# A change to a kernel

A Trainium2 kernel in Tile. Each change is traced through the code before it is run; then its result is given, and at the end why.

## The inputs

From the reference program:

~~~python
D_MODEL = 2048
BATCH = 1
SEQ = 256
DEPTH = 1
CTX_LEN = 256
GRID_W = 64
Q_BLOCK = 128
ROPE_THETA = 10000.0
NORM_EPS = 1e-6
MLA_HEADS = 8
MLA_Q_LORA = 768
MLA_KV_LORA = 512
MLA_NOPE = 128
MLA_ROPE = 64
MLA_V = 128
GQA_HEADS = 8
GQA_KV_HEADS = 2
GQA_HEAD_DIM = 128
D_FF = 5632
CONV_W = 3
N_BRANCH = 2
KV_COLS = MLA_KV_LORA + MLA_ROPE + 2 * GQA_KV_HEADS * GQA_HEAD_DIM
Q_COLS = MLA_Q_LORA + GQA_HEADS * GQA_HEAD_DIM
GATE_COLS = N_BRANCH * D_MODEL
IN_COLS = KV_COLS + Q_COLS + GATE_COLS
KV_SPLITS = [MLA_KV_LORA, MLA_KV_LORA + MLA_ROPE, MLA_KV_LORA + MLA_ROPE + GQA_KV_HEADS * GQA_HEAD_DIM]
kernel_name = "hybrid_mla_gqa_convffn_dit_prefix"
_drawn_inputs = setup_inputs
def setup_inputs(seed: int = 0) -> dict:
    key = jax.random.key(seed)
    ks = jax.random.split(key, 24)
    f32 = jnp.float32
    def nrm(k, shape, scale):
        return jax.random.normal(k, shape, f32) * scale
    def gain(k, shape):
        return 1.0 + 0.01 * jax.random.normal(k, shape, f32)
    L, D = DEPTH, D_MODEL
    return {
        "x": nrm(ks[0], (BATCH, SEQ, D), 1.0),
        "c": nrm(ks[1], (BATCH, D), 1.0),
        "ctx": nrm(ks[2], (BATCH, CTX_LEN, D), 1.0),
        "c_ctx": nrm(ks[3], (D,), 0.5),
        "w_ada": nrm(ks[4], (L, D, 6 * D), 0.5 * D ** -0.5),
        "b_ada": nrm(ks[5], (L, 6 * D), 0.01),
        "norm1_g": gain(ks[6], (L, D)),
        "w_in": nrm(ks[7], (L, D, IN_COLS), D ** -0.5),
        "mla_q_norm_g": gain(ks[8], (L, MLA_Q_LORA)),
        "w_q_up": nrm(ks[9], (L, MLA_Q_LORA, MLA_HEADS * (MLA_NOPE + MLA_ROPE)), MLA_Q_LORA ** -0.5),
        "mla_kv_norm_g": gain(ks[10], (L, MLA_KV_LORA)),
        "w_kv_up": nrm(ks[11], (L, MLA_KV_LORA, MLA_HEADS * (MLA_NOPE + MLA_V)), MLA_KV_LORA ** -0.5),
        "gqa_q_norm_g": gain(ks[12], (L, GQA_HEAD_DIM)),
        "gqa_k_norm_g": gain(ks[13], (L, GQA_HEAD_DIM)),
        "w_br_a": nrm(ks[14], (L, MLA_HEADS * MLA_V, D), (MLA_HEADS * MLA_V) ** -0.5),
        "w_br_b": nrm(ks[15], (L, GQA_HEADS * GQA_HEAD_DIM, D), (GQA_HEADS * GQA_HEAD_DIM) ** -0.5),
        "w_out": nrm(ks[16], (L, D, D), D ** -0.5),
        "norm2_g": gain(ks[17], (L, D)),
        "w_up": nrm(ks[18], (L, D, 2 * D_FF), D ** -0.5),
        "conv_w": nrm(ks[19], (L, CONV_W, 2 * D_FF), CONV_W ** -0.5),
        "conv_b": nrm(ks[20], (L, 2 * D_FF), 0.01),
        "w_down": nrm(ks[21], (L, D_FF, D), D_FF ** -0.5),
        "final_norm_g": gain(ks[22], (D,)),
    }
def setup_inputs(seed=0):
    import zlib
    import numpy as np
    out = dict(_drawn_inputs(seed))
    spreads = {}
    factors = {'ctx': 4.397,
     'c_ctx': 3.467,
     'b_ada': 6.384,
     'norm1_g': 8.0,
     'mla_q_norm_g': 8.0,
     'w_q_up': 4.285,
     'mla_kv_norm_g': 8.0,
     'gqa_q_norm_g': 8.0,
     'gqa_k_norm_g': 8.0,
     'norm2_g': 8.0,
     'conv_b': 8.0,
     'final_norm_g': 5.664}
    for name, (base, spread) in spreads.items():
        noise = np.random.default_rng([zlib.crc32(name.encode()), seed]).standard_normal(out[name].shape)
        drawn = base * np.exp(spread * noise) if base else spread * noise
        out[name] = __import__('jax').numpy.asarray(drawn.astype(out[name].dtype))
    for name, factor in factors.items():
        out[name] = (out[name] * factor).astype(out[name].dtype)
    return out
~~~

## The kernel

This version passes the check below. Parts that the changes do not touch are left out, as marked.

~~~python
from contextlib import ExitStack
import numpy as np
import concourse.bass as bass
import concourse.tile as tile
from concourse import mybir
from concourse.masks import make_identity
F32 = mybir.dt.float32
F32R = mybir.dt.float32r
AF = mybir.ActivationFunctionType
ALU = mybir.AluOpType
AX = mybir.AxisListType
ENG = mybir.EngineType
P = 128
D = 2048
KT = D // P
T = 256
NTOK = 512
CQ0, QB0, GA0 = 1088, 1856, 2880
FF = 5632
FT = FF // P
H = 8
EPS = 1e-6
TAIL = 3
CHUNKS = (2, 3, 3, 4, 4)
def free(ap):
    n = 1
    for s in ap.shape[1:]:
        n *= s
    return n
class Pace:
    def __init__(self):
        self.pe = 0.0
        self.left = {"dve": 0.0, "act": 0.0, "dma": 0.0}
        self.lanes = []
        self.busy = False
    def tensor(self, us):
        self.pe += us
        for k in self.left:
            self.left[k] = max(0.0, self.left[k] - us)
    def add(self, gen, after=0.0, limit=2.0, dma=1e9, prio=1):
        lane = [gen, self.pe + after, limit, dma, prio]
        self.lanes.append(lane)
        self.lanes.sort(key=lambda x: x[4])
        return gen
    def limit(self, gen, limit):
        for lane in self.lanes:
            if lane[0] is gen:
                lane[2] = limit
# ... lines 49 to 63 left out
    def step(self, lane):
        d = next(lane[0], None)
        if d is None:
            self.lanes.remove(lane)
        else:
            lane[1] = self.pe + d
        return True
    def run(self, gen):
        for _ in gen:
            self.tick()
    def finish(self, *gens):
        gens = list(gens)
        self.lanes = [x for x in self.lanes if not any(x[0] is g for g in gens)]
        while gens:
            gens = [g for g in gens if next(g, None) is not None]
    def settle(self, keep=()):
        for lane in list(self.lanes):
            if not any(lane[0] is k for k in keep):
                self.finish(lane[0])
class Engine:
    def __init__(self, eng, pace, key):
        self.eng, self.pace, self.key = eng, pace, key
# ... lines 86 to 101 left out
def build(tc, a):
    with ExitStack() as es:
        es.enter_context(tc.manual_schedule(engines={ENG.PE}))
        _build(tc, tc.nc, es, a)
def _build(tc, nc, es, a):
    pace = Pace()
    PE, POOL = nc.tensor, nc.gpsimd
    ACT, DVE = Engine(nc.scalar, pace, "act"), Engine(nc.vector, pace, "dve")
    run, finish = pace.run, pace.finish
    big = es.enter_context(tc.tile_pool(name="big", bufs=1))
    ring = es.enter_context(tc.tile_pool(name="ring", bufs=4))
    units = es.enter_context(tc.tile_pool(name="units", bufs=3))
    cst = es.enter_context(tc.tile_pool(name="cst", bufs=1))
    tmp = es.enter_context(tc.tile_pool(name="tmp", bufs=3))
    psum = es.enter_context(tc.tile_pool(name="psum", bufs=8, space=bass.MemoryType.PSUM))
    def bank():
        return psum.tile([P, 512], F32, tag="bank", name="bank")
    def slot(tag, shape, dt=F32):
        return big.tile(shape, dt, tag=tag, name=f"s{tag}")
    def small(n, tag="st", bufs=8):
        return tmp.tile([P, n], F32, tag=tag, name=tag, bufs=bufs)
    def scratch(shape, dt=F32):
        return tmp.tile(shape, dt, tag="P", name="scratch", bufs=4)
    def load(src, shape):
        r = ring.tile(shape, F32, tag="raw", name="raw")
        nc.sync.dma_start(r, src)
        pace.left["dma"] += free(r) * P * 4 / 357e3
        return r
    def hi_lo(hi, lo, src):
        ACT.copy(hi, src)
        DVE.tensor_sub(lo, src, hi.bitcast(F32))
    def split(src, shape):
        h = units.tile(shape, F32R, tag="hi", name="hi")
        l = units.tile(shape, F32R, tag="lo", name="lo")
        hi_lo(h, l, src)
        return h, l
    ready = []
    def prepare(n):
        while len(ready) < n:
            u = next(stream, None)
            if u is None:
                break
            ready.append(u)
    def take(ahead=None):
        prepare(1 + (AHEAD if ahead is None else ahead))
        return ready.pop(0)
    def mm(out, lhsT, rhs, start, stop):
        n = free(rhs)
        pace.tensor(n * 0.417e-3 if rhs.dtype == F32R else max(n, 256) * 1.67e-3)
        PE.matmul(out, lhsT, rhs, start=start, stop=stop, skip_group_check=True)
    def mm3(out, lh, ll, rh, rl, first, last):
        mm(out, lh, rh, first, False)
        mm(out, lh, rl, False, False)
        mm(out, ll, rh, False, last)
    def transpose(out, src, n=P):
        pace.tensor(0.11)
        PE.transpose(out, src, ident[:n, :n])
    def flat(ap):
        return ap.rearrange("p a b -> p (a b)")
    mhalf = cst.tile([P, 16], F32, name="mhalf")
    DVE.memset(mhalf, -0.5)
    warm = cst.tile([P, 1], F32, name="warm")
    ACT.activation(warm, mhalf[:, 0:1], AF.Exp)
    ident = cst.tile([P, P], F32, name="ident")
    make_identity(nc, ident)
    ones = cst.tile([P, P], F32, name="ones")
    POOL.memset(ones, 1.0)
    cs = cst.tile([P, 16, 32], F32, name="cs")
    POOL.memset(cs, 0.0)
    def rstd(out, sums, n, cnt, extra=None):
        m = small(8)
        DVE.tensor_scalar(out=m[:, :n], in0=sums, scalar1=1.0 / cnt, scalar2=EPS, op0=ALU.mult, op1=ALU.add)
        POOL.tensor_tensor(out=out, in0=m[:, :n], in1=mhalf[:, :n], op=ALU.pow)
        if extra is not None:
            DVE.tensor_scalar(out=out, in0=out, scalar1=extra, scalar2=None, op0=ALU.mult)
    xin = [slot(g, [P, D]) for g in ("ZC0", "K2", "G2", "G3")]
    def load_tokens(cnd):
        src = a["ctx"][0] if cnd else a["x"][0]
        for t in range(2):
            nc.sync.dma_start(xin[2 * cnd + t], src[t * P:(t + 1) * P, :])
    load_tokens(0)
    craw = tmp.tile([P, 2, 16], F32, tag="craw", bufs=1, name="craw")
    nc.sync.dma_start(craw[:, 0, :], a["c"][0].rearrange("(p j) -> p j", j=16))
    nc.sync.dma_start(craw[:, 1, :], a["c_ctx"].rearrange("(p j) -> p j", j=16))
    def silu_c():
        ex = tmp.tile([P, 2, 16], F32, tag="cex", bufs=1, name="cex")
        ACT.activation(ex, craw, AF.Exp, scale=-1.0)
        DVE.tensor_scalar(out=ex, in0=ex, scalar1=1.0, scalar2=None, op0=ALU.add)
        DVE.reciprocal(ex, ex)
        DVE.tensor_mul(cs.rearrange("p j c -> p c j")[:, 0:2, :], craw, ex)
    rows = slot("ZC1", [P, P])
    vec = cst.tile([P, 5, P], F32, name="vec")
# ... lines 194 to 203 left out
    def turn_vectors(i, n, src):
        ps = bank()
        for j in range(n):
            transpose(ps[:, j * P:(j + 1) * P], src[:, j * P:(j + 1) * P])
        DVE.tensor_copy(vec[:, i:i + n, :], ps[:, :n * P].rearrange("p (a b) -> p a b", b=P))
# ... lines 209 to 212 left out
    tabA = cst.tile([P, 2, 2, 64], F32, name="tabA")
# ... lines 214 to 239 left out
    def norm_tokens(cnd):
        rb = cst.tile([P, T], F32, name=f"rb{cnd}") if False else scratch([P, T])
        rr = []
        def spread(t, ss):
            r = small(1)
            rstd(r, ss, 1, D)
            rt = tmp.tile([P, P], F32, tag="rr", name="rr", bufs=2)
            DVE.tensor_copy(rt, r.broadcast_to([P, P]))
            rr.append(rt)
        for t in range(2):
# ... lines 250 to 253 left out
            else:
                s4 = small(4)
                for i in range(4):
                    ACT.activation(scratch([P, 512]), xin[2 + t][:, i * 512:(i + 1) * 512], AF.Square,
                                   accum_out=s4[:, i:i + 1])
                    yield 0.0
                DVE.reduce_sum(ss, s4, axis=AX.X)
            spread(t, ss)
        def turn(k2):
            ps = bank()
            for k in range(2):
                for t in range(2):
                    transpose(ps[:, (2 * k + t) * P:(2 * k + t + 1) * P],
                              xin[2 * cnd + t][:, (k2 + k) * P:(k2 + k + 1) * P])
            return k2, ps
        def scale(k2, ps):
            DVE.tensor_mul(xn[k2 // 4][:, k2 % 4:k2 % 4 + 2, cnd * T:(cnd + 1) * T],
                           ps.rearrange("p (k t) -> p k t", t=T), rb[:, None, :].broadcast_to([P, 2, T]))
# ... lines 272 to 292 left out
    def gemv_chunk(ci):
# ... lines 294 to 296 left out
        ps = bank()
        for j0 in range(0, 16, jn):
# ... lines 299 to 307 left out
            yield
        sb = scratch([P, 512])
        ACT.copy(sb[:, :cols], ps[:, :cols])
        tp = bank().rearrange("p (k c) -> p k c", c=P)
        for k in range(nk):
            transpose(tp[:, k, :], sb[:, k * P:(k + 1) * P])
        md = tmp.tile([P, 2, 4, 2], F32, tag="md", bufs=3, name="md")
# ... lines 315 to 338 left out
    s2col = cst.tile([P, KT], F32, name="s2col")
    a2col = cst.tile([P, KT], F32, name="a2col")
    gb = {}
    ada_done = set()
    def ada_rest():
        for vname, v, gslot in (("sh2", 3, None), ("sc2", 4, None), ("g2", 5, "K1")):
            for sec in range(2):
# ... lines 346 to 348 left out
                acc = tmp.tile([P, 1024], F32, tag="acc", bufs=1, name="acc")
# ... lines 350 to 360 left out
                if gslot is None:
                    ps = bank()
                    for g in range(2):
                        mm(ps[32 * g:32 * g + 32, :], ones[:, 0:32], acc[:, g * 512:(g + 1) * 512], True, True)
                    sb = scratch([P, 512])
                    ACT.copy(sb[0:64, :], ps[0:64, :])
                    yield 1.5
# ... lines 368 to 378 left out
                else:
                    if sec == 0:
                        gb[vname] = slot(gslot, [P, D])
                    for g in range(2):
                        c = slice(g * 512, (g + 1) * 512)
                        br = tmp.tile([1, 512], F32, tag="P", name="br", bufs=4)
# ... lines 385 to 398 left out
    sel = cst.tile([P, 2, P], F32, name="sel")
# ... lines 400 to 402 left out
    def gate1_sums():
        sums = tmp.tile([P, 1024], F32, tag="acc", bufs=1, name="sums")
# ... lines 405 to 418 left out
    def gate1_rows():
        gb["g1"] = slot("K1", [P, D])
        for n in range(4):
            br = tmp.tile([1, 512], F32, tag="P", name="br", bufs=4)
            nc.sync.dma_start(br, a["b_ada"][0:1, 2 * D + n * 512:2 * D + (n + 1) * 512])
            ps = bank()
            mm(ps, sel[:, n % 2, :], gb["sums"][:, (n // 2) * 512:(n // 2 + 1) * 512], True, False)
            mm(ps, ones[0:1, :], br, False, True)
            ACT.copy(gb["g1"][:, n * 512:(n + 1) * 512], ps)
            yield 1.0
# ... lines 429 to 431 left out
    def evac(key, first, pairs):
        def steps():
            for dst, ps in pairs:
                if first:
                    ACT.copy(dst, ps)
                else:
                    DVE.tensor_add(dst, ps, dst)
                yield 0.0
        if key in evacs:
            finish(evacs[key])
        evacs[key] = pace.add(steps(), limit=LIM_EVAC, prio=0)
    def w_rows(kt0, kn, c0, cn):
        return w_in[kt0 * P:(kt0 + kn) * P, c0:c0 + cn].rearrange("(k p) c -> p k c", p=P)
    def group_T(ps, w, mov, first, last):
        wh, wl = w
        mh, ml = mov
        for n in range(wh.shape[1] // P):
            mm3(ps[n // 2][:, (n % 2) * T:(n % 2 + 1) * T], wh[:, n * P:(n + 1) * P], wl[:, n * P:(n + 1) * P],
                mh, ml, first and n % 2 == 0, last)
    def zk(zt, k):
        return zt[:, 0, k, :], zt[:, 1, k, :]
    def halves(nk):
        return [(k0, min(2, nk - k0)) for k0 in range(0, nk, 2)]
    def block_a(ci):
        kt0, nk, z = starts[ci], CHUNKS[ci], zs[ci]
        if ci == 0:
            acc["kv"] = [slot(f"K0{n}", [P, NTOK]) for n in range(4)]
            acc["pe"] = cst.tile([64, NTOK], F32, name="acc_pe")
        ps = [bank() for _ in range(5)]
# ... lines 461 to 474 left out
        ps = [bank() for _ in range(4)]
# ... lines 476 to 485 left out
    def block_c(ci):
        kt0, nk, z = starts[ci], CHUNKS[ci], zs[ci]
        if ci == 0:
            acc["cq"] = slot("K1", [P, 6, T])
        ps = [bank() for _ in range(3)]
        for kk in range(nk):
            group_T(ps, take(), zk(z[0], kk), kk == 0, kk == nk - 1)
            yield
        evac("c", ci == 0, [(flat(acc["cq"][:, 2 * n:2 * n + 2, :]), ps[n]) for n in range(3)])
# ... lines 495 to 498 left out
        ps = [bank() for _ in range(4)]
# ... lines 500 to 511 left out
    def gview(i, n):
        return flat(gates[i][:, 2 * n:2 * n + 2, :])
    def block_g(cis, g):
        if cis[0] == 0:
            gates[g] = slot(f"G{g}", [P, 8, T])
        ps = [bank() for _ in range(4)]
        ks = [(ci, k) for ci in cis for k in range(CHUNKS[ci])]
        for i, (ci, k) in enumerate(ks):
            group_T(ps, take(), zk(zs[ci][0], k), i == 0, i == len(ks) - 1)
            yield
        evac(f"g{g}", cis[0] == 0, [(gview(g, n), ps[n]) for n in range(4)])
    def order(ci):
        if ci == nch - 1:
            return "bdca"
        o = ORDER0 if ci == 0 else ORDERM
        return "".join(x for x in o if x in "abcd") if ci == nch - 2 else o
    def rows2(w, nk, c0, cn, kt0=0):
        for k0, kn in halves(nk):
            r = load(w[(kt0 + k0) * P:(kt0 + k0 + kn) * P, c0:c0 + cn].rearrange("(k p) c -> p k c", p=P), [P, kn, cn])
            for k in range(kn):
                yield split(r[:, k, :], [P, cn])
    def weights():
        def wb(ci):
            r = load(w_rows(starts[ci], CHUNKS[ci], 576, 512), [P, CHUNKS[ci], 512])
            for k0, kn in halves(CHUNKS[ci]):
                yield split(r[:, k0:k0 + kn, :], [P, kn, 512])
        def win(ci, c0, cn):
            return rows2(w_in, CHUNKS[ci], c0, cn, starts[ci])
# ... lines 540 to 570 left out
    def lane_next(ci, gap):
        for _ in gemv_chunk(ci):
            yield gap
        for cnd in range(2):
            yield from make_z(ci, cnd)
    with tc.manual_schedule(engines={ENG.DVE, ENG.Activation}):
        g0 = gemv_chunk(0)
        for i, _ in enumerate(norm_tokens(0)):
            if i == 3:
                next(g0)
        turn_vectors(0, 1, rows)
        for _ in g0:
            pass
        for _ in make_z(0, 0):
            pass
    def lane_ctx():
        yield from norm_tokens(1)
        yield from make_z(0, 1)
    for ci in range(nch - 1):
        nxt = lane_next(ci + 1, (GAP0, GAP1, GAP2, GAP3)[ci])
        lc = None
        if ci > 0:
            pace.add(nxt, limit=NXT_LIM)
        if ci == REST_CI:
            pace.add(rest, after=REST_AFTER, limit=REST_LIM, dma=REST_DMA, prio=9)
        if ci == 2:
            pace.add(lane_tables(), after=5.0, limit=1.0, prio=8)
        for i, b in enumerate(order(ci)):
            if ci == 0 and i == CTX_AT:
                load_tokens(1)
                lc = pace.add(lane_ctx(), after=CTX_AFTER, limit=CTX_LIM, prio=0)
                pace.add(nxt, limit=NXT_LIM0)
            if lc is not None and b in "ab":
                finish(lc)
                lc = None
            run(block_g([ci], int(b)) if b in "0123" else {"a": block_a, "b": block_b, "c": block_c, "d": block_d}[b](ci))
        finish(nxt)
    last = nch - 1
    zo, zl_ = f"ZL{nch % 2}", f"ZL{last % 2}"
    run(block_b(last))
    run(block_d(last))
    pace.settle([rest])
    def rope(dst, src, cc, ssn, heads, q, tA, tB):
        d = 4 * q
        DVE.tensor_mul(tA.rearrange("p (h d) -> p h d", d=d), src.rearrange("p (h d) -> p h d", d=d),
                       cc.unsqueeze(1).broadcast_to([P, heads, d]))
        sv = src.rearrange("p (h x y q) -> p h x y q", x=2, y=2, q=q)
        tv = tB.rearrange("p (h x y q) -> p h x y q", x=2, y=2, q=q)
        nv = ssn.rearrange("p (x y q) -> p x y q", x=2, y=2)
        for y in range(2):
            DVE.tensor_mul(tv[:, :, :, y, :], sv[:, :, :, 1 - y, :],
                           nv[:, :, y, :].unsqueeze(1).broadcast_to([P, heads, 2, q]))
        DVE.tensor_add(dst, tA, tB)
    ssq = cst.tile([P, 2, 8], F32, name="ssq")
    rq = cst.tile([P, 2, 8], F32, name="rq")
    B = {}
    def head_squares(src, out):
        junk = tmp.tile([P, P], F32, tag="junk", bufs=2, name="junk")
        ACT.activation(junk, src, AF.Square, accum_out=out)
    def prep_b():
        kb, qb = acc["b"], acc["qb"]
        vb = slot("X3", [P, 2, 4, 2 * P], F32R)
        v_raw, kn = kb[:, :, 256:512], kb[:, :, 0:256]
        ssk, rk = small(8), small(8)
        for t in range(4):
            for h in range(2):
                head_squares(kn[:, t, h * P:(h + 1) * P], ssk[:, 2 * t + h:2 * t + h + 1])
            yield 0.0
        rstd(rk, ssk, 8, P)
        for t in range(2):
            for h in range(H):
                head_squares(qb[:, t, h * P:(h + 1) * P], ssq[:, t, h:h + 1])
                if h % 4 == 3:
                    yield 0.0
            rstd(rq[:, t, :], ssq[:, t, :], 8, P, float(P) ** -0.5)
        for t in range(4):
            k4 = kn[:, t, :].rearrange("p (h d) -> p h d", d=P)
            DVE.tensor_mul(k4, k4, rk[:, 2 * t:2 * t + 2].unsqueeze(2).broadcast_to([P, 2, P]))
            if t < 2:
                rt = scratch([P, 2, 256])
                rope(kn[:, t, :], kn[:, t, :], tabG[:, 1, 0, t, :], tabG[:, 1, 1, t, :], 2, 32, rt[:, 0, :], rt[:, 1, :])
            else:
                DVE.tensor_mul(k4, k4, gqk[:, 1, :].unsqueeze(1).broadcast_to([P, 2, P]))
            yield 0.0
        kbT = slot("X2", [P, 2, 2, NTOK], F32R)
        qbh = slot("X0", [P, 4, 512], F32R)
        qbl = slot("X1", [P, 4, 512], F32R)
        B.update(vb=vb, kT=kbT, qh=qbh, ql=qbl)
        def q_rope(t, h4):
            v = qb[:, t, h4 * 512:(h4 + 1) * 512]
            rope(v, v, tabG[:, 0, 0, t, :], tabG[:, 0, 1, t, :], 4, 32, scratch([P, 512]), scratch([P, 512]))
        def q_turn(h2):
            ps = bank()
            for h in range(2):
                for t in range(2):
                    transpose(ps[:, (2 * h + t) * P:(2 * h + t + 1) * P],
                              qb[:, t, (2 * h2 + h) * P:(2 * h2 + h + 1) * P])
            hi_lo(qbh[:, h2, :], qbl[:, h2, :], ps)
        q_rope(0, 0)
        yield 0.0
        for h in range(2):
            ps = bank()
            for t in range(4):
                transpose(ps[:, t * P:(t + 1) * P], kn[:, t, h * P:(h + 1) * P])
            hi_lo(kbT[:, 0, h, :], kbT[:, 1, h, :], ps)
            yield 0.0
        q_rope(1, 0)
        yield 0.0
        hi_lo(vb[:, 0], vb[:, 1], v_raw)
        yield 1.0
        q_turn(0)
        yield 0.0
        q_rope(0, 1)
        yield 0.0
        q_turn(1)
        yield 0.0
        q_rope(1, 1)
        yield 2.0
        q_turn(2)
        yield 0.0
        q_turn(3)
        yield 0.0
    exps = []
    def attn_head(passes, scale, v, oh, ol, ptag):
        pp = []
        for t in range(2):
            s = bank()
            ops = passes(t)
            for i, (l, r) in enumerate(ops):
                mm(s, l, r, i == 0, i == len(ops) - 1)
            mx, nb, sm, rc = small(1), small(1), small(1), small(1)
            DVE.reduce_max(mx, s, axis=AX.X)
            DVE.tensor_scalar(out=nb, in0=mx, scalar1=scale(t), scalar2=-1.0, op0=ALU.mult, op1=ALU.mult)
            p = scratch([P, NTOK])
            exps.append(ACT.activation(p, s, AF.Exp, bias=nb, scale=scale(t), accum_out=sm))
            DVE.reciprocal(rc, sm)
            ACT.activation(p, p, AF.Copy, scale=rc)
            pp.append(p)
            if t == 0:
                yield 0.0
        yield ATT1
        ptp = [bank(), bank()]
        for t in range(2):
            for kb in range(4):
                transpose(ptp[kb // 2][:, (kb % 2) * T + t * P:(kb % 2) * T + (t + 1) * P],
                          pp[t][:, kb * P:(kb + 1) * P])
        pt = slot(ptag, [P, 2, 4, T], F32R)
        for b in range(2):
            hi_lo(flat(pt[:, 0, 2 * b:2 * b + 2, :]), flat(pt[:, 1, 2 * b:2 * b + 2, :]), ptp[b])
        yield ATT2
        o = bank()
        for kb in range(4):
            vh, vl = v(kb)
            mm3(o[:, :T], vh, vl, pt[:, 0, kb, :], pt[:, 1, kb, :], kb == 0, kb == 3)
        ACT.copy(oh, o[:, :T])
        if ol is not None:
            DVE.tensor_sub(ol, o[:, :T], oh.bitcast(F32))
        yield 0.0
    def head_b(h):
        hk = h // 4
        if h == 0:
            B["o"] = slot("Y0", [P, H, T])
        ob = B["o"]
        kbT, qbh, qbl, vb = B["kT"], B["qh"], B["ql"], B["vb"]
        kh, kl = kbT[:, 0, hk, :], kbT[:, 1, hk, :]
        def passes(t):
            c = slice((h % 2) * T + t * P, (h % 2) * T + (t + 1) * P)
            qh, ql = qbh[:, h // 2, c], qbl[:, h // 2, c]
            return [(qh, kh), (qh, kl), (ql, kh)]
        return attn_head(passes, lambda t: rq[:, t, h:h + 1],
                         lambda kb: (vb[:, 0, kb, hk * P:(hk + 1) * P], vb[:, 1, kb, hk * P:(hk + 1) * P]),
                         ob[:, h, :], None, f"K{2 + h % 2}")
    rqa = cst.tile([P, 2], F32, name="rqa")
    kpp = cst.tile([P, 2, NTOK], F32R, name="kpp")
    A = {}
    def squares(blocks, out):
        ACT.activation(out, blocks[0], AF.Square)
        for b in blocks[1:]:
            s = scratch([P, NTOK])
            ACT.activation(s, b, AF.Square)
            DVE.tensor_add(out, out, s)
            yield 0.0
    def prep_cq():
        cq = acc["cq"]
        sq = scratch([P, NTOK])
        yield from squares([flat(cq[:, 2 * i:2 * i + 2, :]) for i in range(3)], sq)
        yield 2.0
        ps = bank()
        for t in range(2):
            for i in range(2):
                mm(ps[:, t:t + 1], sq[:, i * T + t * P:i * T + (t + 1) * P], ones[:, 0:1], t + i == 0, i == 1)
        rstd(rqa, ps[:, 0:2], 2, 768, float(192) ** -0.5)
        qh = slot("ZC0", [P, 6, T], F32R)
        ql = slot("ZC1", [P, 6, T], F32R)
        for n in range(6):
            ACT.activation(qh[:, n, :], cq[:, n, :], AF.Copy, scale=qng[:, n:n + 1])
            DVE.scalar_tensor_tensor(out=ql[:, n, :], in0=cq[:, n, :], scalar=qng[:, n:n + 1],
                                     in1=qh[:, n, :].bitcast(F32), op0=ALU.mult, op1=ALU.subtract)
            if n % 2:
                yield 0.0
        A["qh"], A["ql"] = qh, ql
    def prep_kpe():
        ps = bank().rearrange("p (t d) -> p t d", d=P)
        for t in range(4):
            transpose(ps[:, t, 0:64], acc["pe"][:, t * P:(t + 1) * P], 64)
        kr = tmp.tile([P, 4, 64], F32, tag="kr", bufs=1, name="kr")
        DVE.tensor_copy(kr, ps[:, :, 0:64])
        yield 0.0
        t1 = tmp.tile([P, 2, 64], F32, tag="kt1", bufs=1, name="kt1")
        for t in range(2):
            rope(kr[:, t, :], kr[:, t, :], tabA[:, 0, t, :], tabA[:, 1, t, :], 1, 16, t1[:, 0, :], t1[:, 1, :])
        yield 0.0
        ph, pl = scratch([P, 4, P]), scratch([P, 4, P])
        for i in range(2):
            DVE.tensor_copy(ph[:, :, 64 * i:64 * i + 64].bitcast(F32R), kr)
        POOL.memset(pl[:, :, 64:128], 0.0)
        DVE.tensor_sub(pl[:, :, 0:64], kr, ph[:, :, 0:64])
        yield 2.5
        for i, s in enumerate((ph, pl)):
            ps = bank()
            for t in range(4):
                transpose(ps[:, t * P:(t + 1) * P], s[:, t, :])
            ACT.copy(kpp[:, i, :], ps)
            yield 0.0
    def prep_ckv():
        kv = acc["kv"]
        sq = scratch([P, NTOK])
        yield from squares(kv, sq)
        yield 2.0
        ps = bank()
        for t in range(4):
            mm(ps[:, t:t + 1], sq[:, t * P:(t + 1) * P], ones[:, 0:1], t == 0, True)
        r = small(4)
        rstd(r, ps[:, 0:4], 4, 512)
        yield 1.8
        rbp = bank()
        for t in range(4):
            rr = tmp.tile([P, P], F32, tag="rr", name="rr", bufs=2)
            DVE.tensor_copy(rr, r[:, t:t + 1].broadcast_to([P, P]))
            mm(rbp[:, t * P:(t + 1) * P], rr, ident, t == 0, True)
        rb = scratch([P, NTOK])
        ACT.copy(rb, rbp)
        yield 0.5
        kh, kl = slot("K1", [P, 4, NTOK], F32R), []
        for n in range(4):
            y = scratch([P, NTOK])
            DVE.scalar_tensor_tensor(out=y, in0=kv[n], scalar=kvg[:, n:n + 1],
                                     in1=rb, op0=ALU.mult, op1=ALU.mult)
            kl.append(slot(f"K0{n}", [P, NTOK], F32R))
            hi_lo(kh[:, n, :], kl[n], y)
            yield 0.0
        A["kh"], A["kl"] = kh, kl
    def lane_heads_b(par):
        for h in range(par, H, 2):
            yield from head_b(h)
    def lane_latents():
        yield from prep_cq()
        yield from prep_ckv()
        yield from prep_kpe()
    pace.limit(rest, REST_LIM_B)
    lb = pace.add(prep_b(), limit=1.2)
    run(block_c(last))
    run(block_a(last))
    finish(evacs["a"], evacs["c"])
    lh = [lane_heads_b(i) for i in range(2)]
    ll = lane_latents()
    for g in range(4):
        run(block_g([last - 1, last], g))
        if g == 0:
            finish(lb)
            for i in range(2):
                pace.add(lh[i], after=4.0 * i, limit=LIM_ATT)
            pace.add(ll, limit=LIM_LAT, prio=3)
    finish(ll)
    def q_up(u):
        cqh, cql = A["qh"], A["ql"]
        ps = [bank() for _ in range(2)]
        pq = bank()
        for kt in range(6):
            wh, wl = take()
            for hh in range(4):
                c = slice(hh * 192, hh * 192 + P)
                mm3(ps[hh // 2][:, (hh % 2) * T:(hh % 2 + 1) * T], wh[:, c], wl[:, c], cqh[:, kt, :], cql[:, kt, :],
                    kt == 0 and hh % 2 == 0, kt == 5)
            vh = wh.rearrange("p (h c) -> p h c", c=192)[:, :, P:192]
            vl = wl.rearrange("p (h c) -> p h c", c=192)[:, :, P:192]
            for t in range(2):
                c = slice(t * P, (t + 1) * P)
                mm3(pq[:, t * T:(t + 1) * T], cqh[:, kt, c], cql[:, kt, c], vh, vl, kt == 0 and t == 0, kt == 5)
            yield
        A[u] = ps, pq
    def lane_q(u):
        ps, pq = A[u]
        if u == 0:
            A.update(nh=slot("X0", [P, 4, 512], F32R), nl=slot("X1", [P, 4, 512], F32R), qpk=slot("X2", [P, 2, H, P]),
                     p=slot("X3", [P, 4, 512], F32R))
        qpk, qp = A["qpk"], A["p"]
        for n in range(2):
            hi_lo(A["nh"][:, 2 * u + n, :], A["nl"][:, 2 * u + n, :], ps[n])
            yield 0.0
        tA, tB = scratch([P, 512]), scratch([P, 512])
        for t in range(2):
            c = slice(t * T, (t + 1) * T)
            rope(tA[:, c], pq[:, c], tabA[:, 0, t, :], tabA[:, 1, t, :], 4, 16, tA[:, c], tB[:, c])
            yield 0.0
        qv = tA.rearrange("p (t h d) -> p t h d", t=2, d=64)
        qk = qpk[:, :, 4 * u:4 * u + 4, :]
        for t in range(2):
            DVE.tensor_copy(qk[:, t, :, 0:64].bitcast(F32R), qv[:, t])
            DVE.tensor_sub(qk[:, t, :, 64:128], qv[:, t], qk[:, t, :, 0:64])
        yield 1.5
        for h2 in range(2 * u, 2 * u + 2):
            pt = bank()
            for h in range(2):
                for t in range(2):
                    transpose(pt[:, (2 * h + t) * P:(2 * h + t + 1) * P], qpk[:, t, 2 * h2 + h, :])
            ACT.copy(qp[:, h2, :], pt)
            yield 0.0
    pace.limit(rest, REST_LIM_Q)
    run(q_up(0))
    finish(*lh)
    lq = [pace.add(lane_q(0), limit=3.0, prio=0)]
    run(q_up(1))
    finish(lq[0])
    lq.append(pace.add(lane_q(1), limit=3.0, prio=0))
    def branch(oh, ol, done, before=None):
        for g in range(2):
            ps = [bank() for _ in range(4)]
            for h in range(H):
                if before is not None and h == 6 and g == 0:
                    before()
                group_T(ps, take(), (oh[:, h, :], ol[:, h, :]), h == 0, h == H - 1)
                yield
            def end(g=g, ps=ps):
                for n in range(4):
                    done(g, n, ps[n])
                    yield 0.0
            pace.add(end(), limit=LIM_EVAC, prio=0)
    obh = slot(zl_, [P, H, T], F32R)
    obl = slot(zo, [P, H, T], F32R)
    for h in range(H):
        hi_lo(obh[:, h, :], obl[:, h, :], B["o"][:, h, :])
    def lane_sigmoid():
        for g in (2, 3, 0, 1):
            for n in range(4):
                with tc.issue_after(exps[7 * 2 + 1].ins):
                    ACT.activation(gview(g, n), gview(g, n), AF.Sigmoid)
                yield 0.0
    ls = pace.add(lane_sigmoid(), limit=1.0)
    run(branch(obh, obl, lambda g, n, ps: DVE.tensor_mul(gview(2 + g, n), ps, gview(2 + g, n)),
               lambda: finish(ls)))
    finish(lq[1])
    oah = slot(zl_, [P, H, T], F32R)
    oal = slot("X2", [P, H, T], F32R)
    ckh, ckl = A["kh"], A["kl"]
    qnh, qnl, qp = A["nh"], A["nl"], A["p"]
    def kv_pair(pr):
        pk = [bank() for _ in range(2)]
        pv = [bank() for _ in range(2)]
        for u in range(2):
            wh, wl = take()
            for k in range(2):
                kt = 2 * u + k
                for h in range(2):
                    c = slice(h * 256, h * 256 + P)
                    mm3(pk[h], wh[:, k, c], wl[:, k, c], ckh[:, kt, :], ckl[kt], kt == 0, kt == 3)
                yield
                vh = wh[:, k, :].rearrange("p (h c) -> p h c", c=256)[:, :, P:256]
                vl = wl[:, k, :].rearrange("p (h c) -> p h c", c=256)[:, :, P:256]
                for t in range(4):
                    c = slice(t * P, (t + 1) * P)
                    mm3(pv[t // 2][:, (t % 2) * T:(t % 2 + 1) * T], ckh[:, kt, c], ckl[kt][:, c], vh, vl,
                        kt == 0 and t % 2 == 0, kt == 3)
                yield
        pairs[pr] = (pk, pv)
    pairs = [None] * 4
    def take_kv(pr):
        pk, pv = pairs[pr]
        kk = slot(f"ZC{pr % 2}", [P, 2, 2, NTOK], F32R)
        vv = slot(("Y0", zo)[pr % 2], [P, 2, 2, 512], F32R)
        for i in range(2):
            hi_lo(kk[:, 0, i, :], kk[:, 1, i, :], pk[i])
            yield 0.0
        for i in range(2):
            hi_lo(vv[:, 0, i, :], vv[:, 1, i, :], pv[i])
            yield 0.0
        taken[pr] = kk, vv
    taken = [None] * 4
    def head_a(h):
        kk, vv = taken[h // 2]
        hh = h % 2
        def passes(t):
            c = slice(hh * T + t * P, hh * T + (t + 1) * P)
            qh, ql, qq = qnh[:, h // 2, c], qnl[:, h // 2, c], qp[:, h // 2, c]
            kh, kl = kk[:, 0, hh, :], kk[:, 1, hh, :]
            return [(qh, kh), (qh, kl), (ql, kh), (qq, kpp[:, 0, :]), (qq, kpp[:, 1, :])]
        def vat(kb):
            c = slice((kb % 2) * T + hh * P, (kb % 2) * T + (hh + 1) * P)
            return vv[:, 0, kb // 2, c], vv[:, 1, kb // 2, c]
        return attn_head(passes, lambda t: rqa[:, t:t + 1], vat, oah[:, h, :], oal[:, h, :], f"K{2 + hh}")
    def lane_a(par):
        for pr in range(4):
            while pairs[pr] is None or (par and taken[pr] is None):
                yield 0.2
            if par:
                yield ATT3
            else:
                yield from take_kv(pr)
            yield from head_a(2 * pr + par)
    while DBG[0] < hold[0] or DBG[0] % 8:
        next(rest)
    while hold[0] == 32 and "sc2" not in ada_done:
        next(rest)
    la = [pace.add(lane_a(i), limit=LIM_ATT, prio=1 + i) for i in range(2)]
    g1s = gate1_sums()
    for pr in range(4):
        for i, _ in enumerate(kv_pair(pr)):
            pace.tick()
            if i % 2:
                next(g1s, None)
    for _ in g1s:
        pace.tick()
    hold[0] = 64
    pace.limit(rest, REST_LIM_W)
    lg = pace.add(gate1_rows(), after=3.0, prio=5)
    mgh = [slot(f"X{i}", [P, 8, T], F32R) for i in range(2)]
    mgl = [slot(f"ZC{i}", [P, 8, T], F32R) for i in range(2)]
    def merge(g, n, ps):
        ga = gview(g, n)
        DVE.tensor_mul(ga, ps, ga)
        DVE.tensor_add(ga, ga, gview(2 + g, n))
        hi_lo(flat(mgh[g][:, 2 * n:2 * n + 2, :]), flat(mgl[g][:, 2 * n:2 * n + 2, :]), ga)
    run(branch(oah, oal, merge, lambda: finish(*la)))
    pace.settle([rest])
    x2 = [slot(f"K{2 + t}", [P, D]) for t in range(2)]
    for t in range(2):
        nc.sync.dma_start(x2[t], a["x"][0, t * P:(t + 1) * P, :])
    ss2 = cst.tile([P, 2, 4], F32, name="ss2")
    def residual(ps, gate, t, n, ss):
        c = slice(n * 512, (n + 1) * 512)
        m = scratch([P, 512])
        DVE.tensor_mul(m, ps, gate[:, c])
        DVE.tensor_add(x2[t][:, c], x2[t][:, c], m)
        ACT.activation(m, x2[t][:, c], AF.Square, accum_out=ss[:, t, n:n + 1])
    def w_out_group(g):
        ps = [bank() for _ in range(4)]
        def prod(kt, b, w):
            t, n = b // 2, b % 2
            c = slice(t * P, (t + 1) * P)
            mm3(ps[b], mgh[kt // 8][:, kt % 8, c], mgl[kt // 8][:, kt % 8, c],
                w[0][:, n * 512:(n + 1) * 512], w[1][:, n * 512:(n + 1) * 512], kt == 0, kt == KT - 1)
        for kt in range(KT - 2):
            w = take()
            for b in range(4):
                prod(kt, b, w)
            yield
        w = [take(), take(1)]
        for b in range(4):
            for k in range(2):
                prod(KT - 2 + k, b, w[k])
        yield
        def end():
            for b in range(4):
                residual(ps[b], gb["g1"], b // 2, 2 * g + b % 2, ss2)
                yield 0.0
        if g == 0:
            pace.add(end(), limit=LIM_EVAC, prio=0)
        banks.extend(ps)
    banks = []
    run(w_out_group(0))
    while "sc2" not in ada_done:
        next(rest)
    pace.lanes = [x for x in pace.lanes if x[0] is not rest]
    run(w_out_group(1))
    pace.settle()
    r2 = cst.tile([P, 2], F32, name="r2")
    def normed(t, n):
        y = scratch([P, 512])
        DVE.tensor_scalar(out=y, in0=x2[t][:, n * 512:(n + 1) * 512], scalar1=r2[:, t:t + 1], scalar2=None,
                          op0=ALU.mult)
        return y
    first = []
    def row_scale(t):
        s = small(1)
        DVE.reduce_sum(s, ss2[:, t, :], axis=AX.X)
        rstd(r2[:, t:t + 1], s, 1, D)
    z2h = [slot(f"ZL{i}", [P, 8, T], F32R) for i in range(2)]
    z2l = [slot(f"X{2 + i}", [P, 8, T], F32R) for i in range(2)]
    def z2_parts():
        for n in range(4):
            xh = [normed(t, n) for t in range(2)] if n else first
            for j in range(0, 4, 2):
                ps = bank()
                for k in range(2):
                    for t in range(2):
                        transpose(ps[:, (2 * k + t) * P:(2 * k + t + 1) * P], xh[t][:, (j + k) * P:(j + k + 1) * P])
                zf2 = scratch([P, 2, T])
                for k in range(2):
                    kt = 4 * n + j + k
                    pv, zf = ps[:, k * T:(k + 1) * T], zf2[:, k, :]
                    hv, lv = z2h[kt // 8][:, kt % 8, :], z2l[kt // 8][:, kt % 8, :]
                    ACT.activation(hv, pv, AF.Identity, bias=s2col[:, kt:kt + 1], scale=a2col[:, kt:kt + 1])
                    DVE.tensor_scalar(out=zf, in0=pv, scalar1=a2col[:, kt:kt + 1], scalar2=s2col[:, kt:kt + 1],
                                      op0=ALU.mult, op1=ALU.add)
                    DVE.tensor_sub(lv, zf, hv.bitcast(F32))
                yield
    hid = []
    hslots = ("G0", "G1", "G2", "G3", "X0", "X1")
    def conv(dst, ps, col):
        ACT.activation(dst, ps, AF.Identity, bias=cb_col[:, col:col + 1], scale=cw[1][:, col:col + 1])
        DVE.scalar_tensor_tensor(out=dst[:, 1:T], in0=ps[:, 0:T - 1], scalar=cw[0][:, col:col + 1],
                                 in1=dst[:, 1:T], op0=ALU.mult, op1=ALU.add)
        DVE.scalar_tensor_tensor(out=dst[:, 0:T - 1], in0=ps[:, 1:T], scalar=cw[2][:, col:col + 1],
                                 in1=dst[:, 0:T - 1], op0=ALU.mult, op1=ALU.add)
    def h_split(kt):
        hx = slot(("ZC0", "ZC1", "G2")[kt % 3] if kt > 24 else f"ZC{kt % 2}", [P, 2, T], F32R)
        hi_lo(hx[:, 0, :], hx[:, 1, :], hid[kt // 8][:, kt % 8, :])
        return hx
    def up_group(g, half, zgen=None):
        nt = min(8, FT - 8 * g)
        if half == 0:
            hid.append(slot(hslots[g], [P, nt, T]))
        hs = hid[g]
        c0 = half * FF + g * 1024
        ps = [bank() for _ in range(nt // 2)]
        for kt in range(KT):
            w = take()
            if zgen is not None and kt % 2 == 0:
                next(zgen, None)
            group_T(ps, w, (z2h[kt // 8][:, kt % 8, :], z2l[kt // 8][:, kt % 8, :]), kt == 0, kt == KT - 1)
            yield
        def end():
            for n2 in range(nt // 2):
                hv = flat(hs[:, 2 * n2:2 * n2 + 2, :])
                d = hv if half == 0 else scratch([P, 512])
                for i in range(2):
                    conv(d[:, i * T:(i + 1) * T], ps[n2][:, i * T:(i + 1) * T], c0 // P + 2 * n2 + i)
                    yield 0.0
                if half == 0:
                    ACT.activation(hv, hv, AF.Silu)
                else:
                    DVE.tensor_mul(hv, hv, d)
                yield 0.0
        if "up" in evacs:
            finish(evacs["up"])
        evacs["up"] = pace.add(end(), limit=LIM_EVAC, prio=0)
    zgen = z2_parts()
    with tc.manual_schedule(engines={ENG.DVE, ENG.Activation}):
        for b in range(4):
            residual(banks[4 + b], gb["g1"], b // 2, 2 + b % 2, ss2)
            if b == 2:
                row_scale(0)
        first.append(normed(0, 0))
        row_scale(1)
        first.append(normed(1, 0))
        next(zgen)
        prepare(3)
    pace.add(rest, after=20.0, limit=REST_LIM_U, dma=REST_DMA, prio=9)
    for g in range(6):
        for half in range(2):
            run(up_group(g, half, zgen if g + half == 0 else None))
    finish(evacs["up"])
    finish(rest)
    fg = slot("Y0", [P, D])
    nc.sync.dma_start(fg, a["final_norm_g"].partition_broadcast(P))
    w_d = a["w_down"][0]
    ps = [[bank() for _ in range(4)] for _ in range(2)]
    def down_mm(hx, kt, t, n, wh, wl):
        c = slice(t * P, (t + 1) * P)
        mm3(ps[t][n], hx[:, 0, c], hx[:, 1, c], wh, wl, kt == 0, kt == FT - 1)
    def down():
        for kt in range(FT - TAIL):
            for u in range(2):
                hx, wh, wl = take()
                for t in range(2):
                    for n in range(2):
                        d = slice(n * 512, (n + 1) * 512)
                        down_mm(hx, kt, t, 2 * u + n, wh[:, d], wl[:, d])
                yield
            if kt == 4:
                pace.settle()
    run(down())
    tail = []
    wslots = ("ZL0", "ZL1", "X2", "X3", "G0", "G1")
    for i in range(TAIL):
        kt = FT - TAIL + i
        hx = slot(("ZC0", "ZC1", "G2")[kt % 3], [P, 2, T], F32R)
        hi_lo(hx[:, 0, :], hx[:, 1, :], hid[kt // 8][:, kt % 8, :])
        r = load(w_d[kt * P:(kt + 1) * P, :], [P, D])
        w = []
        for u in range(2):
            wt = slot(wslots[2 * i + u], [P, 2, 1024], F32R)
            hi_lo(wt[:, 0, :], wt[:, 1, :], r[:, u * 1024:(u + 1) * 1024])
            w.append(wt)
        tail.append((kt, hx, w))
    ss3 = cst.tile([P, 2, 4], F32, name="ss3")
    def close(t, outs):
        s, r3 = small(1), small(1)
        DVE.reduce_sum(s, ss3[:, t, :], axis=AX.X)
        rstd(r3, s, 1, D)
        for n in range(4):
            c = slice(n * 512, (n + 1) * 512)
            if t == 1 and n % 2 == 0:
                DVE.tensor_scalar(out=outs[n], in0=outs[n], scalar1=r3, scalar2=None, op0=ALU.mult)
            else:
                ACT.activation(outs[n], outs[n], AF.Copy, scale=r3)
            nc.sync.dma_start(a["out"][0, t * P:(t + 1) * P, c], outs[n])
    for t in range(2):
        outs = []
        for n in range(4):
            for kt, hx, w in tail:
                d = slice((n % 2) * 512, (n % 2 + 1) * 512)
                down_mm(hx, kt, t, n, w[n // 2][:, 0, d], w[n // 2][:, 1, d])
            residual(ps[t][n], gb["g2"], t, n, ss3)
            c = slice(n * 512, (n + 1) * 512)
            y = scratch([P, 512]) if t == 1 and n == 3 else x2[t][:, c]
            DVE.tensor_mul(y, x2[t][:, c], fg[:, c])
            outs.append(y)
        close(t, outs)
DBG = [0]
AHEAD = 2
ORDER0 = "cd01ab23"
ORDERM = "abcd0123"
CTX_AT = 2
CTX_AFTER = 2.0
CTX_LIM = 1.5
NXT_LIM0 = 1.2
REST_LIM_B = 0.8
REST_LIM_Q = 2.0
REST_LIM_W = 0.5
REST_LIM_U = 0.5
GAP0, GAP1, GAP2, GAP3 = 8.0, 8.0, 13.0, 9.0
REST_CI = 1
REST_AFTER = 10.0
NXT_LIM = 1.2
LIM_EVAC = 2.5
LIM_ATT = 4.0
ATT1 = 4.0
ATT2 = 1.5
REST_DMA = 6.0
REST_LIM = 0.5
LIM_LAT = 1.2
ATT3 = 2.0
REST_GAP1 = 0.0
REST_HOLD = 24
_INS = ["x", "c", "ctx", "c_ctx", "w_ada", "b_ada", "norm1_g", "w_in", "mla_q_norm_g", "w_q_up",
        "mla_kv_norm_g", "w_kv_up", "gqa_q_norm_g", "gqa_k_norm_g", "w_br_a", "w_br_b", "w_out",
        "norm2_g", "w_up", "conv_w", "conv_b", "w_down", "final_norm_g"]
def _rope_tables(rot):
    f = np.float32
    half = rot // 2
    pos = np.arange(T)
    grid = np.stack([pos // 64, pos % 64], axis=1).astype(f)
    inv = np.power(f(10000.0), -np.arange(0, half, 2, dtype=f) / f(half)).astype(f)
    ang = (grid[:, :, None] * inv).astype(f)
    c, s = np.cos(ang).astype(f), np.sin(ang).astype(f)
    cc = np.stack([c, c], axis=2).reshape(T, rot)
    ss = np.stack([-s, s], axis=2).reshape(T, rot)
    return np.ascontiguousarray(np.stack([cc, ss]))
def kernel(**inputs):
    import concourse.bacc as _bacc
    from concourse.bass_utils import run_bass_kernel_spmd as _run
    nc = _bacc.Bacc("TRN2", target_bir_lowering=False, num_devices=1, dynamic_dma_scratch_size=1024)
    arrays, a = {}, {}
    given = {n: np.ascontiguousarray(inputs[n]) for n in _INS}
    given["ropeA"] = _rope_tables(64)
    given["ropeB"] = _rope_tables(128)
    for name, v in given.items():
        arrays[f"in_{name}"] = v
        a[name] = nc.dram_tensor(f"in_{name}", v.shape, mybir.dt.from_np(v.dtype), kind="ExternalInput").ap()
    a["out"] = nc.dram_tensor("out", (1, T, D), F32, kind="ExternalOutput").ap()
    with tile.TileContext(nc) as tc:
        build(tc, a)
    r = _run(nc, [arrays], core_ids=[0])
    return r.results[0]["out"]
~~~

## The check

Each version is built for the chip and then run in the instruction-level simulator with its race detector on. The run must end, and the outputs must be finite and agree with the reference within bounds. A version can fail by a data race, a semaphore race, a deadlock, NaN or inf, wrong values, a read of memory that it has not written, or a refusal by the build. The simulator fills memory that was never written with NaN and refuses most reads of bytes that still belong to an earlier tile. Tile gives a tile its slot at its first write; tiles of one tag take their slots in the order in which the code first writes them, while other ready work may be reordered; a deadlock over slots is found when the kernel is built.

## Change 1, to the kernel above

~~~diff
--- before.py
+++ after.py
@@ -1061,13 +1061,13 @@
             xh = [normed(t, n) for t in range(2)] if n else first
             for j in range(0, 4, 2):
                 ps = bank()
-                for k in range(2):
-                    for t in range(2):
+                for t in range(2):
+                    for k in range(2):
                         transpose(ps[:, (2 * k + t) * P:(2 * k + t + 1) * P], xh[t][:, (j + k) * P:(j + k + 1) * P])
-                zf2 = scratch([P, 2, T])
                 for k in range(2):
                     kt = 4 * n + j + k
-                    pv, zf = ps[:, k * T:(k + 1) * T], zf2[:, k, :]
+                    zf = tmp.tile([P, T], F32, tag="zf", bufs=1, name="zf")
+                    pv = ps[:, k * T:(k + 1) * T]
                     hv, lv = z2h[kt // 8][:, kt % 8, :], z2l[kt // 8][:, kt % 8, :]
                     ACT.activation(hv, pv, AF.Identity, bias=s2col[:, kt:kt + 1], scale=a2col[:, kt:kt + 1])
                     DVE.tensor_scalar(out=zf, in0=pv, scalar1=a2col[:, kt:kt + 1], scalar2=s2col[:, kt:kt + 1],
~~~

### Trace

1. The diff has one hunk, in `z2_parts`.
 - The transpose loops swap nesting: same `ps` bank, same indices, new order.
 - `zf2 = scratch([P, 2, T])`, tag `P` (4 bufs), goes.
 - Inside the `k` loop, `zf` becomes `tmp.tile([P, T], F32, tag="zf", bufs=1)`, a new tag; `pv` is the same slice as before.

2. Transpose order. Columns are `(2k+t)*128`. The old order writes offsets 0, 128, 256, 384; the new one writes 0, 256, 128, 384. For n=0, j=0 the sources are `xh[0]` columns 0 and 128, then `xh[1]` columns 0 and 128. The destination of each (k, t) pair is unchanged. Does the order matter to the has_written bits? The Trainium skill states that an fp32 transpose sets the bits and that a first-flagged matmul clears bits, not data, in its bank. Each of the four 128-column blocks is written once, and nothing accumulates over two of them. Every block holds its own transposed data whichever flag is used.

3. Sources on the first trip. `first` holds `normed(0, 0)` and `normed(1, 0)`, both written before `next(zgen)`. Later trips (n=1, 2, 3) write both `normed` tiles before the transposes. Every source is written, and PE reads `xh[0]` twice, then `xh[1]` twice.

4. Rotation of tag `P`. Formerly each j pass took one buffer. Now, of this generator's tiles, only the `normed` ones take them. `xh` stays live through both j passes: two of four buffers. Fewer requests on four buffers cannot add a cycle here.

5. The single `zf` buffer. For each k: DVE `tensor_scalar` writes `zf`, then DVE `tensor_sub(lv, zf, hv.bitcast(F32))` reads it. Does the next k's write wait on something that sits behind it? The release needs only the previous `tensor_sub`, earlier on DVE. That sub needs `hv` from ACT, which needs `ps` and the columns `s2col`, `a2col`. No later DVE instruction is needed, so 16 kt trips pass through one slot in sequence. All 256 columns are written before they are read, and shapes [128,256] agree with `pv` and `lv`. No operand becomes illegal: one PSUM input, SBUF output.

6. Space. The new tag costs 256*4 = 1024 bytes per partition, held by `tmp` for the whole build. How full is SBUF? Pool `big`: the 8192-byte tags are ZC0, ZC1, ZL0, ZL1, K1, K2, K3, G0 to G3, X0 to X3, Y0: 16, so 131072; K00 to K03 add 8192. Total 139264. `ring`: `raw` reaches [P, D], 4*8192 = 32768. `units`: `hi` and `lo` reach 1024 columns, 2*3*4096 = 24576. Running: 196608.

7. Pool `tmp` before the change: P 8192, st 256, craw 128, cex 128, rr 1024, md 192, acc 4096, junk 1024, kr 1024, kt1 512. Total 16576; running 213184.

8. Pool `cst`, printed tiles only, small ones padded to 32 bytes: mhalf 64, warm 32, ident 512, ones 512, cs 2048, vec 2560, tabA 1024, s2col 64, a2col 64, sel 1024, acc_pe 2048, ssq 64, rq 64, rqa 32, kpp 4096, ss2 32, r2 32, ss3 32. Total 14304; running 227488. `tabG` (at least 4096 by its indexing) and `gqk` are defined in left-out lines; with `tabG` in `cst` the sum would be 231584, above 229376, so in the passing code it must live in a reused slot.

9. Limit. The Trainium skill gives 224 KiB = 229376 active bytes per partition, less the DMA descriptor scratch. The kernel sets `dynamic_dma_scratch_size=1024`, so 228352 remain if that size is per partition, as the default 16 KiB carveout is. Before: 227488, spare 864 at most. After: 228512, over by 160. Without the small-tile padding (28+24+24 = 76 bytes) it is still over by 84. Unseen constants only raise the sum. The freed `zf2` returns nothing, because tag `P` keeps four 2048-byte buffers for other users.

10. Weighing. Order, dependencies and values close in steps 2 to 5. The pools do not fit with the extra kilobyte, and that is met at allocation, before any simulation. Remaining doubt: whether the scratch is charged as read in step 9; were it not, 864 bytes would be left for unseen constants. The forecast is a refusal for lack of SBUF space.

Verdict before the run: the build refuses it (chance of passing: 12 in 100).

### Result

The version was refused by the build.

~~~text
ValueError: Not enough space for pool "tmp" with 17.1875 kb per partition, max_allocated=0 in MemoryType.SB. There was 16.875 kb per partition left
  Pool allocated at kernel.py:115
  line 1243, in kernel: build(tc, a)
  line 103, in build: with ExitStack() as es:
~~~

## Trying a fix

Steps 6 to 9 found it: tag `zf` adds 1024 bytes, making `tmp` 17.1875 kb against the 16.875 kb left, 320 bytes over. A repair needs existing bytes; `kr` already reserves one 1024-byte buffer, idle once `finish(ll)` ends `prep_kpe`.

~~~diff
--- before.py
+++ after.py
@@ -1067,5 +1067,5 @@
                 for k in range(2):
                     kt = 4 * n + j + k
-                    zf = tmp.tile([P, T], F32, tag="zf", bufs=1, name="zf")
+                    zf = tmp.tile([P, T], F32, tag="kr", bufs=1, name="zf")
                     pv = ps[:, k * T:(k + 1) * T]
                     hv, lv = z2h[kt // 8][:, kt % 8, :], z2l[kt // 8][:, kt % 8, :]
~~~

Pool `tmp` returns to 16576 bytes, 16.1875 kb, inside 16.875 kb, since [P, 4, 64] and [P, T] both take 1024 bytes. The new risk is the wait of the first `zf` on the last reads of `kr`, which are DVE instructions in `prep_kpe`, much earlier. Each later `zf` waits only for the preceding `tensor_sub`, so no cycle is expected. The swapped transposes write the same disjoint blocks. Chance of passing: 94 in 100.

The patched version passed the check.

The patched version passed, so the pools fit and the shared buffer brings no deadlock, race or wrong values in the check; it was not run on a chip. The patch cures the fault for the check. It gives up only a private slot for `zf`, whose first write now follows the last reads of `kr`. `scratch([P, T])` would also fit, but would return `zf` to tag `P`. The swapped transposes passed only together with it.

## Why change 1 failed

The rule comes from the code and the message: without `offset=`, a pool reserves every tag's buffers at its largest shape, even when tags are not live together, and the whole must fit in what remains. Deleting `scratch([P, 2, T])` returns nothing while tag `P` keeps four buffers. Before the change, `tmp` fitted with 704 bytes to spare, less than one [P, T] tile.

On a chip. The build refuses this version, so no program exists and nothing reaches a chip.

The trace in hindsight. The forecast was right, and for the real cause. Steps 6 to 9 decided it, and steps 6 and 7 hold. Step 2's clause "whichever flag is used" is too strong: an fp32 transpose sets the bits, and a write without the first flag adds where a bit is still set from the bank's earlier use, so the block would then not hold its own data alone. The new order leaves that question as it was, and the verdict did not rest on it. Step 9's "over by 160" was framed as a floor, and the true overrun is twice that. The other pools and the limit together differ from the printed sum by 160 bytes. Step 8 rested on left-out lines for `tabG`, and step 9 on a reading of `dynamic_dma_scratch_size=1024` as bytes per partition; the refusal is consistent with that reading without proving it. The order and dependency findings of steps 2 to 5 could not be tested by the refused build. The patched version ran with the new transpose order and one `zf` buffer, and its pass agrees with them.

To carry over. When a change moves a temporary from a shared tag to a new one in a nearly full SBUF, add up every tag's reserved bytes: with its buffer count unchanged, the old tag shrinks only if no other tile of that tag is as large as the moved temporary.
